# A change to a kernel

A Trainium2 kernel in raw Bass for eight cores. Each change is traced through the code before it is run; then its result is given, and at the end why.

## The inputs

From the reference program:

~~~python
D_MODEL = 1024
BATCH = 8
SEQ = 2048
DEPTH = 1
PLE_DIM = 256
D_FF = 2816
CONV_CH = 512
CONV_K = 3
SSM_WIDTH = 512
SSM_GROUP = 16
SSM_GROUPS = SSM_WIDTH // SSM_GROUP
SSM_STATE = 64
ALPHA = (2.0 * DEPTH) ** 0.25
BETA = (8.0 * DEPTH) ** -0.25
LN_EPS = 1e-5
IN_COLS = 3 * CONV_CH + SSM_WIDTH + 2 * D_MODEL
def setup_inputs(seed: int = 0) -> dict:
    key = jax.random.key(seed)
    ks = jax.random.split(key, 40)
    f32 = jnp.float32
    nrm = lambda k, shape, s: (jax.random.normal(k, shape, f32) * s)
    L = DEPTH
    def gain(k):
        return 1.0 + nrm(k, (L, D_MODEL), 0.01)
    def bias(k, n=D_MODEL):
        return nrm(k, (L, n), 0.01)
    n_idx = jnp.arange(SSM_STATE, dtype=f32)
    lam_re = -0.5 + nrm(ks[20], (L, SSM_GROUPS, SSM_STATE), 0.01)
    lam_im = math.pi * n_idx[None, None, :] + nrm(ks[21], (L, SSM_GROUPS, SSM_STATE), 0.01)
    log_step = jax.random.uniform(ks[22], (L, SSM_GROUPS), f32,
                                  math.log(0.001), math.log(0.1))
    return {
        "x": jax.random.normal(ks[0], (BATCH, SEQ, D_MODEL), f32),
        "p": jax.random.normal(ks[1], (DEPTH, BATCH, SEQ, PLE_DIM), f32),
        "ffn1_w_in": nrm(ks[2], (L, D_MODEL, 2 * D_FF), D_MODEL ** -0.5),
        "ffn1_w_out": nrm(ks[3], (L, D_FF, D_MODEL), BETA * D_FF ** -0.5),
        "ln1_g": gain(ks[4]),
        "ln1_b": bias(ks[5]),
        "mix_w_in": nrm(ks[6], (L, D_MODEL, IN_COLS), D_MODEL ** -0.5),
        "conv_w": nrm(ks[7], (L, CONV_K, CONV_CH), CONV_K ** -0.5),
        "conv_b": bias(ks[8], CONV_CH),
        "conv_w_out": nrm(ks[9], (L, CONV_CH, D_MODEL), BETA * CONV_CH ** -0.5),
        "ssm_lam_re": lam_re,
        "ssm_lam_im": lam_im,
        "ssm_log_step": log_step,
        "ssm_b_re": nrm(ks[23], (L, SSM_GROUPS, SSM_STATE, SSM_GROUP), (2.0 * SSM_GROUP) ** -0.5),
        "ssm_b_im": nrm(ks[24], (L, SSM_GROUPS, SSM_STATE, SSM_GROUP), (2.0 * SSM_GROUP) ** -0.5),
        "ssm_c_re": nrm(ks[25], (L, SSM_GROUPS, SSM_GROUP, SSM_STATE), (2.0 * SSM_STATE) ** -0.5),
        "ssm_c_im": nrm(ks[26], (L, SSM_GROUPS, SSM_GROUP, SSM_STATE), (2.0 * SSM_STATE) ** -0.5),
        "ssm_d": nrm(ks[27], (L, SSM_GROUPS, SSM_GROUP), 1.0),
        "ssm_w_glu": nrm(ks[28], (L, SSM_WIDTH, 2 * D_MODEL), BETA * SSM_WIDTH ** -0.5),
        "mix_w_out": nrm(ks[29], (L, D_MODEL, D_MODEL), BETA * D_MODEL ** -0.5),
        "ln2_g": gain(ks[10]),
        "ln2_b": bias(ks[11]),
        "ffn2_w_in": nrm(ks[12], (L, D_MODEL, 2 * D_FF), D_MODEL ** -0.5),
        "ffn2_w_out": nrm(ks[13], (L, D_FF, D_MODEL), BETA * D_FF ** -0.5),
        "ln3_g": gain(ks[14]),
        "ln3_b": bias(ks[15]),
        "ple_w_in": nrm(ks[16], (L, PLE_DIM, D_MODEL), BETA * PLE_DIM ** -0.5),
        "ple_w_gate": nrm(ks[17], (L, D_MODEL, D_MODEL), D_MODEL ** -0.5),
        "ln4_g": gain(ks[18]),
        "ln4_b": bias(ks[19]),
    }
~~~

## The kernel

This version passes the check below. Parts that the changes do not touch are left out, as marked.

~~~python
import math
from contextlib import ExitStack
import numpy as np
import concourse.bass as bass
import concourse.mybir as mybir
from concourse.bass_utils import run_bass_kernel_spmd
F32 = mybir.dt.float32
BF16 = mybir.dt.bfloat16
U8 = mybir.dt.uint8
AF = mybir.ActivationFunctionType
ALU = mybir.AluOpType
D = 1024
SEQ = 2048
DFF = 2816
NF = DFF // 128
NJ = NF // 2
PLE = 256
ALPHA = 2.0 ** 0.25
EPS = 1e-5
NCORES = 8
PT_AFTER = (31, 32, 33, 34)
TP_AFTER = (35, 37, 39, 41)
NM = 6
MIX_UNITS = [(ft, th) for ft in range(8) for th in range(2)]
WCH = [(0, 6), (6, 12), (12, 17), (17, 22)]
KB = 1024
def chunk_of(k):
    return [i for i, (a, b) in enumerate(WCH) if a <= k < b][0]
def mixer_order():
    def cc(ct):
        return [("cc", ct, th) for th in range(2)]
    def cb(ct):
        return [("cb", ct, th) for th in range(2)]
    gc = [("gc", ft, th) for ft in range(NM) for th in range(2)]
    out = [("su", s) for s in range(8)] + cc(0) + [("ut", q) for q in range(4)]
    out += cc(1) + cb(0) + [("e", 0)] + cc(2) + cb(1) + [("e", 1)] + cc(3) + cb(2) + [("e", 2)] + cb(3) + [("e", 3)]
    out += gc[:9] + [("y", 0), gc[9], ("y", 1), ("y", 2), gc[10], ("y", 3), ("st", 0), ("st", 1), gc[11]]
    out += [("st", 2), ("st", 3)]
    for ft, th in MIX_UNITS:
        if ft >= NM:
            out.append(("gc", ft, th))
        out += [("gs", ft, th), ("ga", ft, th)]
    return out
def psum_order():
    out = []
    for m in range(2):
        for st in range(2):
            for j in range(NJ):
                for f in (2 * j, 2 * j + 1):
                    for th in range(2):
                        out.append(("f", m, st, f, th))
                        if m == 0 and st == 0 and 2 * f + th in PT_AFTER:
                            out.append(("pt", PT_AFTER.index(2 * f + th)))
                        if m == 0 and st == 0 and 2 * f + th in TP_AFTER:
                            out.append(("tp", TP_AFTER.index(2 * f + th)))
            for s in range(9):
                if s < 8:
                    out.append(("o", m, st, s))
                if s > 0:
                    out.append(("t", m, 1 + 2 * st, s - 1))
            if st == 0:
                out += [(k[0], m) + k[1:] for k in mixer_order()]
                for s in range(10):
                    if s < 8:
                        out.append(("mo", m, s))
                    if s > 1:
                        out.append(("t", m, 2, s - 2))
        out += [("pg", m, 0)]
        for s in range(8):
            out += [("pg", m, s + 1)] * (s < 7) + [("pe", m, s)]
    return out
PSN = {k: i for i, k in enumerate(psum_order())}
def weight_order():
    out = []
    for m in range(2):
        for st in range(2):
            out += [("f", m, st, j) for j in range(NJ)]
            if st == 0:
                out += [("su", m), ("cc", m, 0), ("cb", m), ("cc", m, 1)] + [("gc", m, q) for q in range(3)]
                out += [("gs", m, q) for q in range(3)] + [("gc", m, 3), ("gs", m, 3)]
        out += [("pg", m, hf) for hf in range(2)]
    return out
WKEYS = weight_order()
WN = {k: i for i, k in enumerate(WKEYS)}
def last_use_of_weights(key):
# ... lines 86 to 97 left out
    return ("pg", key[1], 7)
def tile_no(m, ln, s):
    return (m * 4 + ln) * 8 + s
def build_program():
    nc = bass.Bass("TRN2", target_bir_lowering=False)
    es = ExitStack()
    def din(name, shape):
        return nc.dram_tensor(name, list(shape), F32, kind="ExternalInput").ap()
# ... lines 106 to 109 left out
    wo_d = [din("ffn%d_w_out" % i, (128, NF, D)) for i in (1, 2)]
    lng_d = [din("ln%d_g" % i, (1, D)) for i in range(1, 5)]
    lnb_d = [din("ln%d_b" % i, (1, D)) for i in range(1, 5)]
    mcc_d = din("mix_w_cc_ch", (2, 128, 4096))
    msu_d = din("mix_w_su", (128, 4096))
# ... lines 115 to 124 left out
    cs_d = nc.dram_tensor("phasors", [128, 2, 16, 128], F32).ap()
    out_d = nc.dram_tensor("out", [SEQ, D], F32, kind="ExternalOutput").ap()
    OFF = {}
    cur = 0
    for name, nbytes in (("X", 32 * KB), ("XT", 16 * KB), ("GB", 8 * KB), ("R1", 44 * KB), ("R2", 44 * KB),
                         ("R3", 24 * KB), ("S5C", 24 * KB), ("MISC", 16000)):
        OFF[name] = cur
        cur += nbytes
    arena = es.enter_context(nc.sbuf_tensor("arena", [128, cur], U8))
    def view(off, dtype, shape):
        n = 1
        for s in shape:
            n *= s
        a = arena[:, off:off + n * (4 if dtype == F32 else 2)].bitcast(dtype)
        if len(shape) == 1:
            return a
        names = " ".join("d%d" % i for i in range(len(shape)))
        kw = {"d%d" % i: shape[i] for i in range(len(shape) - 1)}
        return a.rearrange("p (%s) -> p %s" % (names, names), **kw)
    mo = OFF["MISC"]
    def misc(shape, dtype=F32):
        nonlocal mo
        n = 1
        for s in shape:
            n *= s
        v = view(mo, dtype, shape)
        mo = (mo + n * (4 if dtype == F32 else 2) + 63) // 64 * 64
        return v
    R1o, R2o = OFF["R1"], OFF["R2"]
    X = view(OFF["X"], F32, [8, 1024])
    XT = view(OFF["XT"], BF16, [8, 1024])
    GB = view(OFF["GB"], F32, [2, 1024])
    H = view(R1o, BF16, [NF, 1024])
    WOUT = view(R2o, BF16, [NF, 1024])
    WS = [view(OFF["R3"] + 8 * KB * i, BF16, [4096]) for i in range(3)]
    WS8 = [w.rearrange("p (k c) -> p k c", k=8) for w in WS]
    TOEP = view(OFF["S5C"], BF16, [32, 128])
    PT = view(OFF["S5C"] + 8 * KB, BF16, [32, 2, 64])
    QB = view(OFF["S5C"] + 16 * KB, BF16, [16, 2, 128])
    CSP = view(OFF["S5C"], F32, [2, 16, 129])
    IDF = misc([128])
    IDB = misc([128], BF16)
    XBo = mo
    MASK4 = misc([512])
    PWR = misc([2, 16, 8])
    mo = max(mo, XBo + 4 * KB)
    XB = [view(XBo + 2 * KB * i, BF16, [1024]) for i in range(2)]
    CW = misc([4, 4])
    VH = misc([2, 4, 2])
    SC = misc([16, 2])
    RHO = misc([16])
    P128 = misc([2, 16])
    CT = misc([2, 16, 2])
    DSK = misc([32])
    LNS = [misc([6]) for _ in range(2)]
    HALFPI = misc([1])
    ZZ1o = mo
    SM = misc([22, 16])
    PW = misc([2, 16, 9])
    mo = ZZ1o + 4160
    TO = mo
    TMPA = [misc([512]) for _ in range(2)]
# ... lines 187 to 189 left out
    MHALF = misc([1])
    assert mo <= OFF["MISC"] + 16000
    GBs = view(OFF["GB"], F32, [6, 16, 16])
    PN = view(OFF["X"], F32, [16, 2, 128])
    QN = view(OFF["X"] + 16 * KB, F32, [16, 2, 128])
    PNB = view(OFF["X"] + 16 * KB, BF16, [16, 2, 128])
    TMASK = view(OFF["X"] + 24 * KB, F32, [2, 4, 128])
    TA = view(R2o, F32, [16, 128])
    (LR, LI, LS, DT, AA, TH, MAG, ZR, ZI, T1, T2, T3, T4,
     AR, DEN, WR, WI, ER, NI, IR, II) = [SM[:, i, :] for i in range(21)]
    CS = view(R1o, F32, [2, 16, 128])
    SU4 = view(R1o + 16 * KB, BF16, [32, 8, 16])
    UT = view(R1o + 24 * KB, BF16, [32, 128])
    V = view(R1o + 32 * KB, F32, [16, 2, 128])
    TR = [view(R1o + 48 * KB + 4 * KB * i, F32, [4, 2, 128]) for i in range(2)]
    SBF = view(R1o + 56 * KB, BF16, [16, 2, 128])
    CBZ = view(R1o + 64 * KB, BF16, [4, 1024])
    VV = [view(R1o + 72 * KB + 5 * KB * i, F32, [10, 128]) for i in range(2)]
    ZZ = [view(R1o + 82 * KB, F32, [8, 128]), view(ZZ1o, F32, [8, 128])]
    M1 = [view(R1o + o * KB, F32, [1024]) for o in (16, 20, 72, 76, 80, 84)]
    WMO = view(R1o, BF16, [8, 1024])
    MT = [view(R1o + 24 * KB + 4 * KB * i, F32, [2, 512]) for i in range(2)]
    MG = view(R1o + 32 * KB, BF16, [8, 1024])
    STM = view(R1o + 48 * KB, BF16, [8, 512])
    ST_ = view(R1o + 56 * KB, BF16, [4, 1024])
    WPI = view(R1o + 24 * KB, BF16, [2, 1024])
    PTT = view(R1o + 8 * KB, BF16, [2, 1024])
    EEp = [view(R1o + 12 * KB + 4 * KB * i, F32, [1024]) for i in range(2)]
    T0 = view(TO, F32, [1024])
    T_LN = [[T0, T0], [T0, view(R1o + 16 * KB, F32, [1024])], [T0, T0],
            [view(R1o + 20 * KB, F32, [1024]), view(R1o + 28 * KB, F32, [1024])]]
    PSALL = es.enter_context(nc.psum_tensor("psall", [128, 4096], F32))
    def bank(key, h=0):
        b = 2 * (PSN[key] % 4) + h
        return PSALL[:, 512 * b:512 * b + 512]
    def pair(key):
        b = 2 * (PSN[key] % 4)
        return PSALL[:, 512 * b:512 * b + 1024]
    def sem(name):
        return es.enter_context(nc.semaphore(name))
    s_full = sem("psum_full")
    s_free = [sem("psum_free%d" % i) for i in range(4)]
    s_x = [sem("x_loaded%d" % i) for i in range(8)]
# ... lines 233 to 242 left out
    s_cs = [sem("phasors_stored"), sem("phasors_loaded")]
    s_pw = sem("scratch_free")
    s_const = sem("constants")
    s_idf = sem("masks")
    s_v = sem("dve_steps")
    s_a = sem("act_steps")
    s_sq = sem("square_done")
    s_var = sem("variance_done")
    s_z4 = sem("ple_sum_done")
    s_rstd = sem("rstd_done")
    s_y = sem("ln_done")
    s_xb = sem("xb_cast")
    s_ptan = sem("pro_act")
    s_ptdv = sem("pro_dve")
    s_tm = sem("mixer_tmp")
    s_sbf = sem("sbf_done")
    s_silu = sem("silu_done")
    s_sig = sem("sigmoid_done")
    s_conv = sem("conv_done")
    s_z0 = sem("conv_first_term")
    def full(eng, key):
        eng.wait_ge(s_full, PSN[key] + 1)
    def free(ins, key):
        ins.then_inc(s_free[PSN[key] % 4], 1)
    def wait_freed(eng, key):
        eng.wait_ge(s_free[PSN[key] % 4], PSN[key] // 4 + 1)
    x_v = x_d.rearrange("(m c s) d -> m c s d", m=2, s=8)
    o_v = out_d.rearrange("(m c s) d -> m c s d", m=2, s=8)
    def sp_program(sp):
# ... lines 272 to 280 left out
        for m in range(2):
            for ln in range(4):
                if ln == 1:
                    if m == 0:
                        sp.wait_ge(s_cs[0], 16)
                    full(sp, ("o", m, 0, 7))
                    sp.dma_start(out=CS, in_=cs_d).then_inc(s_cs[1], 16)
                if m > 0 or ln > 0:
                    sp.wait_ge(s_y, tile_no(m, ln, 0))
                sp.dma_start(out=GB[:, 0, :], in_=lng_d[ln][0].partition_broadcast(128)).then_inc(s_gb, 16)
                sp.dma_start(out=GB[:, 1, :], in_=lnb_d[ln][0].partition_broadcast(128)).then_inc(s_gb, 16)
            for s in range(8):
                sp.wait_ge(s_y, tile_no(m, 3, s) + 1)
                sp.dma_start(out=o_v[m, :, s, :], in_=X[:, s, :]).then_inc(s_out[s], 16)
                if m == 0:
# ... lines 296 to 299 left out
    def pool_program(pool):
# ... lines 301 to 306 left out
        def slot_of(key):
            n = WN[key]
            if n >= 3:
                full(pool, last_use_of_weights(WKEYS[n - 3]))
            return n % 3
        def load(key, src):
            i = slot_of(key)
            n = 3072 if key[0] == "gc" else 4096
            pool.dma_start(out=WS[i][:, 0:n], in_=src).then_inc(s_ws[i], 16)
        def load_wout(st, ci):
            a, b = WCH[ci]
            pool.dma_start(out=WOUT[:, a:b, :], in_=wo_d[st][:, a:b, :]).then_inc(s_wo[ci], 16)
        def load_xt(m, th):
            pool.dma_start(out=XT[:, :, th * 512:(th + 1) * 512],
                           in_=xt_d[m, th].rearrange("p (k c) -> p k c", k=8)).then_inc(s_xt[th], 16)
        def rstd(m, ln, s):
            n = tile_no(m, ln, s)
            st = LNS[n % 2]
            pool.wait_ge(s_var, n + 1)
            pool.tensor_tensor(st[:, 5:6], st[:, 3:4], MHALF, ALU.pow).then_inc(s_rstd, 1)
# ... lines 327 to 331 left out
        for m in range(2):
            for st in range(2):
                for j in range(NJ):
                    if j + 3 < NJ:
                        load(("f", m, st, j + 3), wi_d[st][j + 3])
                    if j % 2 == 0 and j < 8:
                        if j == 0 and st == 0 and m == 1:
                            full(pool, ("o", 0, 1, 7))
                        if j == 0 and st == 1:
                            full(pool, ("mo", m, 7))
                        ci = j // 2 if m + st > 0 else (1, 2, 3, 0)[j // 2]
                        if m + st == 0 and ci == 0:
                            pool.wait_ge(s_ptdv, 2)
                        load_wout(st, ci)
# ... lines 346 to 374 left out
            for s in range(8):
                if m == 0 and s % 4 == 3:
                    full(pool, ("pg", 0, s))
                    load_xt(1, s // 4)
                if m == 0 and s == 7:
                    for j in (1, 2):
                        load(("f", 1, 0, j), wi_d[0][j])
                rstd(m, 3, s)
    def pe_program(pe):
        order = iter(psum_order())
        def take(key):
            assert next(order) == key, key
            n = PSN[key]
            if n >= 4:
                pe.wait_ge(s_free[n % 4], n // 4)
        def weights(key):
            i = WN[key] % 3
            pe.wait_ge(s_ws[i], 16 * (WN[key] // 3 + 1))
            return i
        def transposes(m, ln, s):
            key = ("t", m, ln, s)
            n = tile_no(m, ln - 1, s)
            pe.wait_ge(s_xb, 24 * m + 8 * (ln - 1) + s + 1)
            take(key)
            psb = bank(key).bitcast(BF16)
            for k in range(8):
                ins = pe.transpose(psb[:, k * 128:(k + 1) * 128], XB[n % 2][:, k * 128:(k + 1) * 128], IDB)
            ins.then_inc(s_full, 1)
        def ffn(m, st):
            for j in range(NJ):
                w = WS8[weights(("f", m, st, j))]
                for fl in range(2):
                    for th in range(2):
                        key = ("f", m, st, 2 * j + fl, th)
                        if j == 0 and fl == 0 and st == 0:
                            pe.wait_ge(s_xt[th], 16 * (m + 1))
                        if j == 0 and fl == 0 and st == 1:
                            for i in range(4):
                                wait_freed(pe, ("t", m, 2, 4 * th + i))
                        take(key)
                        for h in range(2):
                            for k in range(8):
                                ins = pe.matmul(bank(key, h), lhsT=w[:, k, 256 * h + fl * 128:256 * h + fl * 128 + 128],
                                                rhs=XT[:, k, th * 512:(th + 1) * 512], start=k == 0, stop=k == 7)
                        ins.then_inc(s_full, 1)
                        u = 4 * j + 2 * fl + th
                        if m == 0 and st == 0 and u in PT_AFTER:
                            tables_pt(PT_AFTER.index(u))
                        if m == 0 and st == 0 and u in TP_AFTER:
                            tables_tp(TP_AFTER.index(u))
            for s in range(9):
                if s < 8:
                    key = ("o", m, st, s)
                    take(key)
                    for h in range(2):
                        for k in range(NF):
                            if s % 4 == 0 and h == 0:
                                wait_freed(pe, ("f", m, st, k, s // 4))
                            if s == 0 and h == 0 and k in (0, 6, 12, 17):
                                pe.wait_ge(s_wo[chunk_of(k)], 16 * (2 * m + st + 1))
                            ins = pe.matmul(bank(key, h), lhsT=H[:, k, s * 128:(s + 1) * 128],
                                            rhs=WOUT[:, k, h * 512:(h + 1) * 512], start=k == 0, stop=k == NF - 1)
                    ins.then_inc(s_full, 1)
                if s > 0:
                    transposes(m, 1 + 2 * st, s - 1)
        def tables_pt(q):
            if q == 0:
                pe.wait_ge(s_ptdv, 1)
            take(("pt", q))
            for i in range(8):
                gp, ri = 4 * q + i // 2, i % 2
                ins = pe.transpose(pair(("pt", q))[:, i * 128:(i + 1) * 128], PN[:, gp, ri, :], IDF)
            ins.then_inc(s_full, 1)
        def tables_tp(q):
            if q == 0:
                pe.wait_ge(s_ptan, 5)
            take(("tp", q))
            for par in range(2):
                sl = slice(par * 64, (par + 1) * 64)
                for gpl in range(4):
                    gp = 4 * q + gpl
                    for ri in range(2):
                        ins = pe.matmul(bank(("tp", q), par)[:, gpl * 128:(gpl + 1) * 128], lhsT=PNB[sl, gp, ri, :],
                                        rhs=QB[sl, gp, ri, :], start=ri == 0, stop=ri == 1)
            ins.then_inc(s_full, 1)
        def mixer(m):
            for key in mixer_order():
                kind, full_key = key[0], (key[0], m) + key[1:]
                b0, b1 = bank(full_key, 0), bank(full_key, 1)
                if kind == "su":
                    s = key[1]
                    w = WS8[weights(("su", m))]
                    wait_freed(pe, ("t", m, 1, s))
                    take(full_key)
                    for k in range(8):
                        ins = pe.matmul(b0, lhsT=XT[:, k, s * 128:(s + 1) * 128], rhs=w[:, k, :],
                                        start=k == 0, stop=k == 7)
                elif kind == "cc":
                    ct, th = key[1:]
                    w = WS8[weights(("cc", m, ct // 2))]
                    take(full_key)
                    for h in range(2):
                        c0 = 256 * h + (ct % 2) * 128
                        for k in range(8):
                            ins = pe.matmul(bank(full_key, h), lhsT=w[:, k, c0:c0 + 128],
                                            rhs=XT[:, k, th * 512:(th + 1) * 512], start=k == 0, stop=k == 7)
                elif kind == "cb":
                    ct, th = key[1:]
                    w = WS8[weights(("cb", m))]
                    take(full_key)
                    for k in range(8):
                        ins = pe.matmul(b0, lhsT=w[:, k, ct * 128:(ct + 1) * 128],
                                        rhs=XT[:, k, th * 512:(th + 1) * 512], start=k == 0, stop=k == 7)
                elif kind == "ut":
                    q = key[1]
                    if q == 0:
                        for s in range(4, 8):
                            wait_freed(pe, ("su", m, s))
                    take(full_key)
                    psb = b0.bitcast(BF16)
                    for gl in range(8):
                        ins = pe.transpose(psb[:, gl * 128:(gl + 1) * 128],
                                           SU4[:, 8 * q + gl, :, :].rearrange("p s j -> p (s j)"), IDB)
                elif kind == "e":
                    q = key[1]
                    wait_freed(pe, ("ut", m, q))
                    take(full_key)
                    for gpl in range(4):
                        for par in range(2):
# ... lines 504 to 508 left out
                elif kind == "gc":
# ... lines 510 to 513 left out
                    wco = w[:, 1024:1536].rearrange("p (k c) -> p k c", k=4)
                    if ft == 0 and th == 0:
                        for i in range(4):
                            wait_freed(pe, ("cb", m, 2 + i // 2, i % 2))
                    take(full_key)
                    for k in range(8):
                        pe.matmul(b0, lhsT=wgc[:, k, :], rhs=XT[:, k, hs], start=k == 0, stop=k == 7)
                    for k in range(4):
                        ins = pe.matmul(b1, lhsT=wco[:, k, :], rhs=CBZ[:, k, hs], start=k == 0, stop=k == 3)
                elif kind == "y":
                    q = key[1]
                    pe.wait_ge(s_sbf, 4 * m + q + 1)
                    take(full_key)
                    for par in range(2):
                        sl = slice(par * 64, (par + 1) * 64)
                        for gpl in range(4):
                            gp = 4 * q + gpl
                            g = 2 * gp + par
                            o = bank(full_key, par)[:, gpl * 128:(gpl + 1) * 128]
                            pe.matmul(o, lhsT=UT[:, g, :], rhs=TOEP[:, g, :], start=True, stop=False)
                            for ri in range(2):
                                ins = pe.matmul(o, lhsT=SBF[sl, gp, ri, :], rhs=QB[sl, gp, ri, :],
                                                start=False, stop=ri == 1)
                elif kind == "st":
                    kt = key[1]
                    wait_freed(pe, ("y", m, kt))
                    take(full_key)
                    psb = b0.bitcast(BF16)
                    for t in range(8):
                        ins = pe.transpose(psb[:, t * 128:(t + 1) * 128], STM[:, t, kt * 128:(kt + 1) * 128], IDB)
                elif kind == "gs":
                    ft, th = key[1:]
# ... lines 546 to 549 left out
                    wgb = w[:, 1536:2048].rearrange("p (k c) -> p k c", k=4)
                    take(full_key)
                    for k in range(8):
                        pe.matmul(b0, lhsT=wgs[:, k, :], rhs=XT[:, k, hs], start=k == 0, stop=k == 7)
                    if ft == 0 and th == 0:
                        for kt in range(4):
                            wait_freed(pe, ("st", m, kt))
                    for k in range(4):
                        ins = pe.matmul(b1, lhsT=wgb[:, k, :], rhs=ST_[:, k, hs], start=k == 0, stop=k == 3)
                else:
                    take(full_key)
                    for k in range(4):
                        ins = pe.matmul(b0, lhsT=wga[:, k, :], rhs=ST_[:, k, hs], start=k == 0, stop=k == 3)
                ins.then_inc(s_full, 1)
            pe.wait_ge(s_wmo, 16 * (m + 1))
            for s in range(10):
                if s < 8:
                    key = ("mo", m, s)
                    if s % 4 == 0:
                        pe.wait_ge(s_tm, 16 * m + 15 + s // 4)
                    take(key)
                    for h in range(2):
                        for k in range(8):
                            ins = pe.matmul(bank(key, h), lhsT=MG[:, k, s * 128:(s + 1) * 128],
                                            rhs=WMO[:, k, h * 512:(h + 1) * 512], start=k == 0, stop=k == 7)
                    ins.then_inc(s_full, 1)
                if s > 1:
                    transposes(m, 2, s - 2)
        def ple(m):
            sl = [weights(("pg", m, 0)), weights(("pg", m, 1))]
            def gate(s):
                wait_freed(pe, ("t", m, 3, s))
                key = ("pg", m, s)
                take(key)
                for hf in range(2):
                    for k in range(8):
                        ins = pe.matmul(bank(key, hf), lhsT=XT[:, k, s * 128:(s + 1) * 128],
                                        rhs=WS8[sl[hf]][:, k, :], start=k == 0, stop=k == 7)
                ins.then_inc(s_full, 1)
            gate(0)
            for s in range(8):
                if s < 7:
                    gate(s + 1)
                if s == 0:
                    pe.wait_ge(s_p, 16 * (m + 1))
                    pe.wait_ge(s_wpi, 16 * (m + 1))
                key = ("pe", m, s)
                take(key)
                for hf in range(2):
                    for kt in range(2):
                        ins = pe.matmul(bank(key, hf), lhsT=PTT[:, kt, s * 128:(s + 1) * 128],
                                        rhs=WPI[:, kt, hf * 512:(hf + 1) * 512], start=kt == 0, stop=kt == 1)
                ins.then_inc(s_full, 1)
        pe.wait_ge(s_idf, 2)
        pe.wait_ge(s_const, 2)
        for m in range(2):
            ffn(m, 0)
            mixer(m)
            ffn(m, 1)
            ple(m)
    def act_program(act):
        def evac_t(m, ln, s):
            key = ("t", m, ln, s)
            full(act, key)
            free(act.activation(out=XT[:, :, s * 128:(s + 1) * 128],
                                in_=bank(key).bitcast(BF16).rearrange("p (a b) -> p a b", a=8), func=AF.Copy), key)
        def square(m, l, s, src_key):
            n = tile_no(m, l, s)
            if src_key is None:
                act.wait_ge(s_z4, 8 * m + s + 1)
            else:
                wait_freed(act, src_key)
            if s >= 2 and l < 3:
                full(act, ("t", m, l + 1, s - 2))
            act.activation(out=XB[n % 2], in_=X[:, s, :], func=AF.Square, accum_out=LNS[n % 2][:, 4:5]).then_inc(s_sq, 1)
        def cast(m, l, s):
            n = tile_no(m, l, s)
            act.wait_ge(s_y, n + 1)
            act.activation(out=XB[n % 2], in_=X[:, s, :], func=AF.Copy).then_inc(s_xb, 1)
        def tables_pt(q):
            key = ("pt", q)
            full(act, key)
            if q == 0:
                act.wait_ge(s_cs[0], 16)
            for i in range(4):
                gp = 4 * q + i
                ins = act.activation(out=PT[:, 2 * gp:2 * gp + 2, :, :],
                                     in_=pair(key)[:, i * 256:(i + 1) * 256].rearrange(
                                         "p (ri par n) -> p par ri n", ri=2, par=2), func=AF.Copy)
            free(ins, key)
        def tables_cast(i):
            if i < 2:
                act.wait_ge(s_ptdv, 2)
                act.activation(out=QB[:, 8 * i:8 * i + 8], in_=QN[:, 8 * i:8 * i + 8], func=AF.Copy).then_inc(s_ptan, 1)
            else:
                act.wait_ge(s_ptan, 4)
                for h in range(2):
                    ins = act.activation(out=PNB[:, 8 * h:8 * h + 8], in_=PN[:, 8 * h:8 * h + 8], func=AF.Copy)
                ins.then_inc(s_ptan, 1)
        def ffn(m, st):
            for f in range(NF):
                for th in range(2):
                    u = 2 * f + th
                    if m == 0 and st == 0 and u == 1:
                        act.wait_ge(s_par, 16)
                        act.activation(out=DT, in_=LS, func=AF.Exp).then_inc(s_ptan, 1)
                    if m == 0 and st == 0 and u == 2:
                        act.wait_ge(s_v, 2)
                        act.activation(out=MAG, in_=AA, func=AF.Exp)
                        act.activation(out=RHO, in_=AA, func=AF.Exp, scale=8.0)
                        act.activation(out=ER, in_=AA, func=AF.Exp, scale=-8.0)
                        act.activation(out=ZI, in_=TH, func=AF.Sin, scale=1.0 / 32)
                        act.activation(out=ZR, in_=TH, func=AF.Sin, scale=1.0 / 32, bias=HALFPI).then_inc(s_ptan, 1)
                    key = ("f", m, st, f, th)
                    full(act, key)
                    if u >= 2:
                        wait_freed(act, ("f", m, st, (u - 2) // 2, th))
                    act.activation(out=TMPA[u % 2], in_=bank(key, 0), func=AF.Silu).then_inc(s_silu, 1)
                    if m == 0 and st == 0 and u in PT_AFTER:
                        tables_pt(PT_AFTER.index(u))
                        if u - PT_AFTER[0] < 3:
                            tables_cast(u - PT_AFTER[0])
            for s in range(8):
                square(m, 2 * st, s, ("o", m, st, s))
                if s > 0:
                    evac_t(m, 1 + 2 * st, s - 1)
                cast(m, 2 * st, s)
            evac_t(m, 1 + 2 * st, 7)
        def mixer(m):
            for key in mixer_order():
                kind, full_key = key[0], (key[0], m) + key[1:]
                b0, b1 = bank(full_key, 0), bank(full_key, 1)
                if kind == "su":
                    full(act, full_key)
                    free(act.activation(out=SU4[:, :, key[1], :], in_=b0.rearrange("p (g j) -> p g j", g=32),
                                        func=AF.Copy), full_key)
                elif kind == "cc":
                    ct, th = key[1:]
                    u = 2 * ct + th
                    full(act, full_key)
                    if u >= 2:
                        wait_freed(act, ("cc", m, ct - 1, th))
                    act.activation(out=TMPA[th], in_=b1, func=AF.Copy).then_inc(s_silu, 1)
                    if th == 1:
                        wait_freed(act, ("cc", m, ct, 0))
                        wait_freed(act, ("cc", m, ct, 1))
                        if ct >= 2:
                            wait_freed(act, ("cb", m, ct - 2, 0))
                            wait_freed(act, ("cb", m, ct - 2, 1))
                        if m == 0 and ct == 0:
                            act.wait_ge(s_bc, 48)
                        v = VV[ct % 2]
                        act.activation(out=v[:, 0:2, 1:128], in_=v[:, 8:10, 0:127], func=AF.Copy)
                        act.activation(out=v[:, 0:2, 0], in_=VH[:, m, ct, :], func=AF.Copy)
                        if m == 0:
                            act.activation(out=VH[:, 1, ct, :], in_=v[:, 8:10, 127], func=AF.Copy).then_inc(s_a, 1)
                            act.wait_ge(s_a, ct + 1)
                        act.activation(out=ZZ[ct % 2], in_=v[:, 2:10, :], func=AF.Identity,
                                       bias=CW[:, ct, 3:4], scale=CW[:, ct, 2:3]).then_inc(s_z0, 1)
                elif kind == "ut":
                    q = key[1]
                    full(act, full_key)
                    free(act.activation(out=UT[:, 8 * q:8 * q + 8, :].rearrange("p a b -> p (a b)"),
                                        in_=b0.bitcast(BF16), func=AF.Copy), full_key)
                elif kind == "gc":
                    ft, th = key[1:]
# ... lines 716 to 720 left out
                    else:
                        act.wait_ge(s_tm, 16 * m + 2 * ft + th - 1)
                    act.activation(out=TMPA[th], in_=b0, func=AF.Tanh, scale=0.5).then_inc(s_sig, 1)
                elif kind == "y":
                    q = key[1]
# ... lines 726 to 728 left out
                    for par in range(2):
                        ins = act.activation(
                            out=STM[:, :, 128 * q:128 * q + 128].rearrange("p t (g two i) -> p two g t i", two=2, i=16)[:, par],
                            in_=bank(full_key, par).rearrange("p (g t i) -> p g t i", g=4, t=8),
                            func=AF.Gelu_apprx_tanh)
                    free(ins, full_key)
                elif kind == "st" and key[1] % 2 == 0:
                    full(act, full_key)
                    if key[1] == 0:
                        full(act, ("y", m, 3))
                    free(act.activation(out=ST_[:, key[1], :], in_=b0.bitcast(BF16), func=AF.Copy), full_key)
                elif kind == "gs":
                    u = 2 * key[1] + key[2]
                    full(act, full_key)
                    if u >= 2:
                        act.wait_ge(s_tm, 16 * m + u - 1)
                    free(act.activation(out=MT[u % 2], in_=pair(full_key).rearrange("p (a b) -> p a b", a=2),
                                        func=AF.Tanh, scale=0.5), full_key)
            for s in range(8):
                square(m, 1, s, ("mo", m, s))
                if s > 1:
                    evac_t(m, 2, s - 2)
                if s > 0:
                    cast(m, 1, s - 1)
            cast(m, 1, 7)
            evac_t(m, 2, 6)
            evac_t(m, 2, 7)
        def ple(m):
            def gate(s):
                key = ("pg", m, s)
                full(act, key)
                if s >= 2:
                    act.wait_ge(s_z4, 8 * m + s - 1)
                free(act.activation(out=EEp[s % 2], in_=pair(key), func=AF.Sigmoid), key)
            gate(0)
            for s in range(8):
                if s < 7:
                    gate(s + 1)
                square(m, 3, s, None)
# ... lines 768 to 773 left out
    def dve_program(dve):
        nv = 0
        def chain(ins):
            nonlocal nv
            ins.then_inc(s_v, 1)
            nv += 1
            dve.wait_ge(s_v, nv)
        def tt(o, a, b, op):
            chain(dve.tensor_tensor(o, a, b, op))
        def ts(o, a, s1, s2, op0, op1=None):
            if s2 is None:
                chain(dve.tensor_scalar(o, a, s1, None, op0))
            else:
                chain(dve.tensor_scalar(o, a, s1, s2, op0, op1))
        def cp(o, a):
            chain(dve.tensor_copy(o, a))
        def ln_sum(m, l, s, src, src_key, scal, eps):
            n = tile_no(m, l, s)
            st = LNS[n % 2]
            t = T_LN[l][s % 2]
# ... lines 794 to 802 left out
            else:
                free(ins, src_key)
                wait_freed(dve, src_key)
            ts(st[:, 1:2], st[:, 0:1], -1.0 / 1024, None, ALU.mult)
# ... lines 807 to 815 left out
        def ln_out(m, l, s):
            n = tile_no(m, l, s)
            dve.wait_ge(s_rstd, n + 1)
            dve.scalar_tensor_tensor(out=X[:, s, :], in0=T_LN[l][s % 2], scalar=LNS[n % 2][:, 5:6], in1=GB[:, 1, :],
                                     op0=ALU.mult, op1=ALU.add).then_inc(s_y, 1)
        def prologue():
# ... lines 822 to 826 left out
            def square(n):
                for _ in range(n):
                    tt(T1, ZR, ZR, ALU.mult)
                    tt(T2, ZI, ZI, ALU.mult)
                    tt(T3, ZR, ZI, ALU.mult)
                    tt(ZR, T1, T2, ALU.subtract)
                    ts(ZI, T3, 2.0, None, ALU.mult)
            def unit_length():
                tt(T1, ZR, ZR, ALU.mult)
                tt(T2, ZI, ZI, ALU.mult)
                tt(T1, T1, T2, ALU.add)
                ts(T1, T1, -0.5, 1.5, ALU.mult, ALU.add)
                tt(ZR, ZR, T1, ALU.mult)
                tt(ZI, ZI, T1, ALU.mult)
            def cmul(orr, oi, ar, ai, br, bi, t1, t2):
                tt(orr, ar, br, ALU.mult)
                tt(t1, ai, bi, ALU.mult)
                tt(orr, orr, t1, ALU.subtract)
                tt(oi, ar, bi, ALU.mult)
                tt(t2, ai, br, ALU.mult)
                tt(oi, oi, t2, ALU.add)
            def doubling(tab, n, t):
                br = tab[:, 0, :, n:n + 1].broadcast_to([128, 16, n])
                bi = tab[:, 1, :, n:n + 1].broadcast_to([128, 16, n])
                cmul(tab[:, 0, :, n + 1:2 * n + 1], tab[:, 1, :, n + 1:2 * n + 1],
                     tab[:, 0, :, 1:n + 1], tab[:, 1, :, 1:n + 1], br, bi, t, t)
# ... lines 853 to 909 left out
            def wide(x):
                return x.unsqueeze(2).broadcast_to([128, 16, 16])
# ... lines 912 to 915 left out
            def v4(ap):
                return ap.rearrange("p g (s j) -> p g s j", s=8)
            def pw_b(pw, ri):
                return pw[:, ri, :, :].unsqueeze(3).broadcast_to([128, 16, 8, 16])
            def bc_b(x):
                return x.unsqueeze(2).broadcast_to([128, 16, 8, 16])
# ... lines 922 to 924 left out
            PWQ = PW[:, :, :, 1:9]
# ... lines 926 to 951 left out
        def tables_tp(q):
            key = ("tp", q)
            full(dve, key)
            msk = MASK4.rearrange("p (a b) -> p a b", a=4).unsqueeze(1).broadcast_to([128, 2, 4, 128])
            tt(TMASK, pair(key).rearrange("p (a b c) -> p a b c", a=2, b=4), msk, ALU.mult)
            for gpl in range(4):
                for par in range(2):
                    g = 2 * (4 * q + gpl) + par
                    ins = dve.scalar_tensor_tensor(out=TOEP[:, g, :], in0=IDF, scalar=DSK[:, g:g + 1],
                                                   in1=TMASK[:, par, gpl, :], op0=ALU.mult, op1=ALU.add)
            free(ins, key)
            wait_freed(dve, key)
        def ffn(m, st):
            steps = prologue() if m == 0 and st == 0 else iter(())
            for f in range(NF):
                for th in range(2):
                    u = 2 * f + th
                    key = ("f", m, st, f, th)
                    full(dve, key)
                    dve.wait_ge(s_silu, (2 * m + st) * 44 + 8 * (m + st) + u + 1)
                    free(dve.tensor_tensor(H[:, f, th * 512:(th + 1) * 512], TMPA[u % 2], bank(key, 1), ALU.mult), key)
                    next(steps, None)
                    if m == 0 and st == 0 and u == PT_AFTER[0] - 1:
                        assert next(steps, "end") == "end"
                    if m == 0 and st == 0 and u in TP_AFTER:
                        tables_tp(TP_AFTER.index(u))
            for s in range(8):
                ln_sum(m, 2 * st, s, pair(("o", m, st, s)), ("o", m, st, s), 2 * ALPHA, EPS4)
                ln_out(m, 2 * st, s)
        def rotate_in(m, q):
# ... lines 982 to 989 left out
            tt(TR[0], e, cr, ALU.mult)
            free(dve.tensor_tensor(TR[1], e, ci, ALU.mult), key)
            wait_freed(dve, key)
            tt(V[:, g4, 0, :], TR[0][:, :, 0, :], TR[1][:, :, 1, :], ALU.add)
# ... lines 994 to 999 left out
        def rotate_out(m, q):
            g4 = slice(4 * q, 4 * q + 4)
            cr = CS[:, 0, g4, 1:128].unsqueeze(2).broadcast_to([128, 4, 2, 127])
            ci = CS[:, 1, g4, 1:128].unsqueeze(2).broadcast_to([128, 4, 2, 127])
            v = V[:, g4, :, 0:127]
            t0, t1 = TR[0][:, :, :, 0:127], TR[1][:, :, :, 0:127]
            tt(t0, v, cr, ALU.mult)
            tt(t1, v, ci, ALU.mult)
            cp(SBF[:, g4, :, 0], SC[:, g4, :])
            tt(SBF[:, g4, 0, 1:128], t0[:, :, 0, :], t1[:, :, 1, :], ALU.subtract)
            dve.tensor_tensor(SBF[:, g4, 1, 1:128], t0[:, :, 1, :], t1[:, :, 0, :], ALU.add).then_inc(s_sbf, 1)
            dve.wait_ge(s_sbf, 4 * m + q + 1)
        def carry(m):
            last = V[:, :, :, 127]
            tt(CT[:, 0], last, P128[:, 0, :].unsqueeze(2).broadcast_to([128, 16, 2]), ALU.mult)
            tt(CT[:, 1], last, P128[:, 1, :].unsqueeze(2).broadcast_to([128, 16, 2]), ALU.mult)
            tt(SC[:, :, 0], CT[:, 0, :, 0], CT[:, 1, :, 1], ALU.subtract)
            tt(SC[:, :, 1], CT[:, 0, :, 1], CT[:, 1, :, 0], ALU.add)
        def conv(m, ct):
            v, z = VV[ct % 2], ZZ[ct % 2]
            for th in range(2):
                wait_freed(dve, ("cc", m, ct, th))
            dve.wait_ge(s_z0, 4 * m + ct + 1)
            for r, k in ((1, 1), (0, 0)):
                chain(dve.scalar_tensor_tensor(out=z, in0=v[:, r:r + 8, :], scalar=CW[:, ct, k:k + 1], in1=z,
                                               op0=ALU.mult, op1=ALU.add))
        def mixer(m):
            for key in mixer_order():
                kind, full_key = key[0], (key[0], m) + key[1:]
                b0, b1 = bank(full_key, 0), bank(full_key, 1)
                if kind == "cc":
                    ct, th = key[1:]
                    full(dve, full_key)
                    dve.wait_ge(s_silu, (2 * m + 1) * 44 + 8 * m + 2 * ct + th + 1)
                    free(dve.tensor_tensor(VV[ct % 2][:, 2 + 4 * th:6 + 4 * th, :], b0.rearrange("p (a b) -> p a b", a=4),
                                           TMPA[th].rearrange("p (a b) -> p a b", a=4), ALU.mult), full_key)
                elif kind == "e":
                    rotate_in(m, key[1])
                elif kind == "cb":
                    ct, th = key[1:]
                    if ct == 0 and th == 0:
                        conv(m, 0)
                    full(dve, full_key)
                    free(dve.tensor_tensor(CBZ[:, ct, th * 512:(th + 1) * 512], b0,
                                           ZZ[ct % 2][:, 4 * th:4 * th + 4, :].rearrange("p a b -> p (a b)"), ALU.mult), full_key)
                    if th == 1 and ct < 3:
                        conv(m, ct + 1)
                elif kind == "gc":
                    ft, th = key[1:]
                    full(dve, full_key)
                    dve.wait_ge(s_sig, 16 * m + 2 * ft + th + 1)
                    if ft < NM:
                        o = M1[ft][:, th * 512:(th + 1) * 512]
                    else:
                        o = TMPA[th]
                    free(dve.scalar_tensor_tensor(out=o, in0=TMPA[th], scalar=1.0, in1=b1, op0=ALU.add, op1=ALU.mult),
                         full_key)
                    if ft < 4 and th == 1:
                        rotate_out(m, ft)
                    if ft == 3 and th == 1:
                        carry(m)
                elif kind == "st" and key[1] % 2 == 1:
                    full(dve, full_key)
                    if key[1] == 1:
                        full(dve, ("y", m, 3))
                    free(dve.tensor_copy(ST_[:, key[1], :], b0.bitcast(BF16)), full_key)
                elif kind == "ga":
                    ft, th = key[1:]
                    t2, t3 = MT[(2 * ft + th) % 2][:, 0, :], MT[(2 * ft + th) % 2][:, 1, :]
                    wait_freed(dve, ("gs", m, ft, th))
                    full(dve, full_key)
                    free(dve.scalar_tensor_tensor(out=t3, in0=t3, scalar=1.0, in1=b0, op0=ALU.add, op1=ALU.mult), full_key)
                    wait_freed(dve, full_key)
                    chain(dve.scalar_tensor_tensor(out=t2, in0=t2, scalar=1.0, in1=t3, op0=ALU.add, op1=ALU.mult))
                    m1 = M1[ft][:, th * 512:(th + 1) * 512] if ft < NM else TMPA[th]
                    wait_freed(dve, ("gc", m, ft, th))
                    dve.scalar_tensor_tensor(out=MG[:, ft, th * 512:(th + 1) * 512], in0=m1, scalar=2.0, in1=t2,
                                             op0=ALU.mult, op1=ALU.add).then_inc(s_tm, 1)
            for s in range(8):
                ln_sum(m, 1, s, pair(("mo", m, s)), ("mo", m, s), 4 * ALPHA, EPS16)
                if s > 0:
                    ln_out(m, 1, s - 1)
            ln_out(m, 1, 7)
        def ple(m):
            for s in range(8):
                key = ("pe", m, s)
                full(dve, key)
                wait_freed(dve, ("pg", m, s))
                free(dve.tensor_tensor(EEp[s % 2], pair(key), EEp[s % 2], ALU.mult), key)
                wait_freed(dve, key)
                ln_sum(m, 3, s, EEp[s % 2], None, ALPHA, EPS1)
                if s > 0:
                    ln_out(m, 3, s - 1)
            ln_out(m, 3, 7)
# ... lines 1094 to 1102 left out
        dve.wait_ge(s_idf, 2)
        dve.tensor_copy(IDB, IDF).then_inc(s_const, 1)
        for m in range(2):
            ffn(m, 0)
# ... lines 1107 to 1116 left out
_NC_CACHE = {}
def kernel(**inputs):
# ... lines 1119 to 1123 left out
    def rows(a):
        return a.reshape(-1, 128, a.shape[1]).transpose(1, 0, 2)
    def flat(a, lead):
        return np.ascontiguousarray(a).reshape(a.shape[:lead] + (-1,))
    def by_state(a):
        return a.reshape((16, 2, 64) + a.shape[2:]).transpose((1, 2, 0) + tuple(range(3, a.ndim + 1))).reshape(
            (128, 16) + a.shape[2:])
# ... lines 1131 to 1142 left out
    def per_ft(parts, q):
        return np.concatenate([flat(a[:, :, c0 + 128 * ft:c0 + 128 * ft + 128], 1) for ft in (2 * q, 2 * q + 1)
                               for a, c0 in parts], axis=1)
# ... lines 1146 to 1154 left out
    shared["ssm_d"] = np.ascontiguousarray(np.tile(f["ssm_d"].T, (8, 1)))
# ... lines 1156 to 1169 left out
~~~

## The check

Each version is built for the chip and then run in the instruction-level simulator with its race detector on. The run must end, and the outputs must be finite and agree with the reference within bounds. A version can fail by a data race, a semaphore race, a deadlock, NaN or inf, wrong values, a read of memory that it has not written, or a refusal by the build. The simulator fills memory that was never written with NaN and refuses most reads of bytes that still belong to an earlier tile.

## Change 1, to the kernel above

~~~diff
--- before.py
+++ after.py
@@ -53,18 +53,10 @@
                             out.append(("pt", PT_AFTER.index(2 * f + th)))
                         if m == 0 and st == 0 and 2 * f + th in TP_AFTER:
                             out.append(("tp", TP_AFTER.index(2 * f + th)))
-            for s in range(9):
-                if s < 8:
-                    out.append(("o", m, st, s))
-                if s > 0:
-                    out.append(("t", m, 1 + 2 * st, s - 1))
+            out += [("o", m, st, s) for s in range(8)]
             if st == 0:
                 out += [(k[0], m) + k[1:] for k in mixer_order()]
-                for s in range(10):
-                    if s < 8:
-                        out.append(("mo", m, s))
-                    if s > 1:
-                        out.append(("t", m, 2, s - 2))
+                out += [("mo", m, s) for s in range(8)]
         out += [("pg", m, 0)]
         for s in range(8):
             out += [("pg", m, s + 1)] * (s < 7) + [("pe", m, s)]
@@ -252,6 +244,7 @@
     s_rstd = sem("rstd_done")
     s_y = sem("ln_done")
     s_xb = sem("xb_cast")
+    s_tt = [sem("tile_transposed%d" % i) for i in range(8)]
     s_ptan = sem("pro_act")
     s_ptdv = sem("pro_dve")
     s_tm = sem("mixer_tmp")
@@ -391,15 +384,8 @@
             i = WN[key] % 3
             pe.wait_ge(s_ws[i], 16 * (WN[key] // 3 + 1))
             return i
-        def transposes(m, ln, s):
-            key = ("t", m, ln, s)
-            n = tile_no(m, ln - 1, s)
-            pe.wait_ge(s_xb, 24 * m + 8 * (ln - 1) + s + 1)
-            take(key)
-            psb = bank(key).bitcast(BF16)
-            for k in range(8):
-                ins = pe.transpose(psb[:, k * 128:(k + 1) * 128], XB[n % 2][:, k * 128:(k + 1) * 128], IDB)
-            ins.then_inc(s_full, 1)
+        def transposed(m, ln, s):
+            pe.wait_ge(s_tt[s], 16 * (3 * m + ln))
         def ffn(m, st):
             for j in range(NJ):
                 w = WS8[weights(("f", m, st, j))]
@@ -410,7 +396,7 @@
                             pe.wait_ge(s_xt[th], 16 * (m + 1))
                         if j == 0 and fl == 0 and st == 1:
                             for i in range(4):
-                                wait_freed(pe, ("t", m, 2, 4 * th + i))
+                                transposed(m, 2, 4 * th + i)
                         take(key)
                         for h in range(2):
                             for k in range(8):
@@ -422,7 +408,7 @@
                             tables_pt(PT_AFTER.index(u))
                         if m == 0 and st == 0 and u in TP_AFTER:
                             tables_tp(TP_AFTER.index(u))
-            for s in range(9):
+            for s in range(8):
                 if s < 8:
                     key = ("o", m, st, s)
                     take(key)
@@ -435,8 +421,6 @@
                             ins = pe.matmul(bank(key, h), lhsT=H[:, k, s * 128:(s + 1) * 128],
                                             rhs=WOUT[:, k, h * 512:(h + 1) * 512], start=k == 0, stop=k == NF - 1)
                     ins.then_inc(s_full, 1)
-                if s > 0:
-                    transposes(m, 1 + 2 * st, s - 1)
         def tables_pt(q):
             if q == 0:
                 pe.wait_ge(s_ptdv, 1)
@@ -464,7 +448,7 @@
                 if kind == "su":
                     s = key[1]
                     w = WS8[weights(("su", m))]
-                    wait_freed(pe, ("t", m, 1, s))
+                    transposed(m, 1, s)
                     take(full_key)
                     for k in range(8):
                         ins = pe.matmul(b0, lhsT=XT[:, k, s * 128:(s + 1) * 128], rhs=w[:, k, :],
@@ -562,7 +546,7 @@
                         ins = pe.matmul(b0, lhsT=wga[:, k, :], rhs=ST_[:, k, hs], start=k == 0, stop=k == 3)
                 ins.then_inc(s_full, 1)
             pe.wait_ge(s_wmo, 16 * (m + 1))
-            for s in range(10):
+            for s in range(8):
                 if s < 8:
                     key = ("mo", m, s)
                     if s % 4 == 0:
@@ -573,12 +557,10 @@
                             ins = pe.matmul(bank(key, h), lhsT=MG[:, k, s * 128:(s + 1) * 128],
                                             rhs=WMO[:, k, h * 512:(h + 1) * 512], start=k == 0, stop=k == 7)
                     ins.then_inc(s_full, 1)
-                if s > 1:
-                    transposes(m, 2, s - 2)
         def ple(m):
             sl = [weights(("pg", m, 0)), weights(("pg", m, 1))]
             def gate(s):
-                wait_freed(pe, ("t", m, 3, s))
+                transposed(m, 3, s)
                 key = ("pg", m, s)
                 take(key)
                 for hf in range(2):
@@ -608,11 +590,6 @@
             ffn(m, 1)
             ple(m)
     def act_program(act):
-        def evac_t(m, ln, s):
-            key = ("t", m, ln, s)
-            full(act, key)
-            free(act.activation(out=XT[:, :, s * 128:(s + 1) * 128],
-                                in_=bank(key).bitcast(BF16).rearrange("p (a b) -> p a b", a=8), func=AF.Copy), key)
         def square(m, l, s, src_key):
             n = tile_no(m, l, s)
             if src_key is None:
@@ -620,12 +597,14 @@
             else:
                 wait_freed(act, src_key)
             if s >= 2 and l < 3:
-                full(act, ("t", m, l + 1, s - 2))
+                act.wait_ge(s_tt[s - 2], 16 * (3 * m + l + 1))
             act.activation(out=XB[n % 2], in_=X[:, s, :], func=AF.Square, accum_out=LNS[n % 2][:, 4:5]).then_inc(s_sq, 1)
         def cast(m, l, s):
             n = tile_no(m, l, s)
             act.wait_ge(s_y, n + 1)
             act.activation(out=XB[n % 2], in_=X[:, s, :], func=AF.Copy).then_inc(s_xb, 1)
+            act.wait_ge(s_xb, 24 * m + 8 * l + s + 1)
+            act.dma_start_transpose(out=XT[:, :, s * 128:(s + 1) * 128], in_=XB[n % 2]).then_inc(s_tt[s], 16)
         def tables_pt(q):
             key = ("pt", q)
             full(act, key)
@@ -671,10 +650,7 @@
                             tables_cast(u - PT_AFTER[0])
             for s in range(8):
                 square(m, 2 * st, s, ("o", m, st, s))
-                if s > 0:
-                    evac_t(m, 1 + 2 * st, s - 1)
                 cast(m, 2 * st, s)
-            evac_t(m, 1 + 2 * st, 7)
         def mixer(m):
             for key in mixer_order():
                 kind, full_key = key[0], (key[0], m) + key[1:]
@@ -746,13 +722,9 @@
                                         func=AF.Tanh, scale=0.5), full_key)
             for s in range(8):
                 square(m, 1, s, ("mo", m, s))
-                if s > 1:
-                    evac_t(m, 2, s - 2)
                 if s > 0:
                     cast(m, 1, s - 1)
             cast(m, 1, 7)
-            evac_t(m, 2, 6)
-            evac_t(m, 2, 7)
         def ple(m):
             def gate(s):
                 key = ("pg", m, s)
~~~

### Trace

1. The hunks in diff order.
   - `psum_order`: all `t` keys go, so `PSN` numbers shift. `o` and `mo` become plain runs of eight.
   - New `s_tt`, eight semaphores, one per tile index `s`.
   - PE: `transposes` is replaced by `transposed(m, ln, s)`, a wait on `s_tt[s]` for `16 * (3 * m + ln)`. It is used in `ffn` (first `f` of st 1), `su` and `gate`.
   - PE loops after `o` and `mo` lose their transpose calls.
   - ACT: `evac_t` and all its calls go. `square` now waits on `s_tt[s - 2]`.
   - ACT: `cast` waits on its own `s_xb`, then issues `act.dma_start_transpose` from `XB[n % 2]` into `XT[:, :, s * 128:(s + 1) * 128]`, with +16 on `s_tt[s]`.

2. PSUM numbering. Do PE and the list still agree? For m 0, st 0 the list gives 44 `f` keys with the 4 `pt` and 4 `tp` keys inserted, so `o` 0..7 are numbers 52..59. PE takes in the same order, and `assert next(order) == key` checks it. `su` 0 is number 60, bank pair 0, and `take` asks `s_free[0]` for 15. The frees of numbers 0, 4, ..., 56 make 15. The last of these is `o` 4, freed by DVE in `ln_sum`. Each number in the printed sections is still freed once, so the count holds.

3. `s_tt` values. In `cast(m, l, s)` the DMA for layer l is increment number 3m + l + 1 on `s_tt[s]`, with l in 0, 1, 2. The first trip, m 0 l 0, reaches 16 and `transposed(0, 1, s)` asks 16. For m 0 l 2 it reaches 48 and `transposed(0, 3, s)` asks 48. For m 1 l 0 it reaches 64, and 16 * (3 + 1) = 64. The last, m 1 l 2, is 96 and 16 * 6 = 96. `square` at layer l asks 16 * (3m + l + 1), the same layer's tile s - 2. The counts are consistent.

4. Can two increments of one `s_tt[s]` be in flight together? The next DMA on `s_tt[s]` is a layer later. Between them PE waits in `su` (all eight), in the first `f` keys of st 1 (0..3 for th 0, 4..7 for th 1), or in `gate(s)`, and ACT's next `cast` on that index follows an `o` or `mo` result that PE issues later. Increments are therefore separated by a wait.

5. Operands of the transpose. The source is SBUF bf16, 128 partitions by 1024, and the destination is SBUF XT, `[128, 8, 128]`. The Trainium skill's page on DMA bandwidth and descriptors asks for a 2-byte dtype, a partition count that is a multiple of 16, an SBUF destination, 32-byte alignment and issue from SP or ACT. Each XT slice starts at a multiple of 256 bytes. XB starts at `XBo` plus 0 or 2 KiB, where `mo` is rounded to 64. One element (c, k*128 + p) belongs at [p, k, c], which is what the PE transposes delivered; the exact folding by this instruction is not stated by the Trainium skill. The printed transposes all come from ACT, so there is one stream.

6. Does the DMA read XB before the cast has landed? `.then_inc(s_xb, 1)` is followed by `act.wait_ge(s_xb, 24 * m + 8 * l + s + 1)`. For m 0 l 0 s 0 this is 1; for m 1 l 2 s 7 it is 24 + 16 + 8 = 48, equal to the 48 casts. Closed.

7. Does the DMA overwrite XT while PE still reads it? `cast(m, 0, 0)` waits `s_y`, which follows DVE's `ln_sum` on `o` 0, which PE issues after all `f` matmuls. For layer 1, `mo` comes after every `gc` and `gs`. For layer 2, `o` of st 1 comes after its `f` keys. Readers after the write wait through `transposed`: `su` on each s, then `cc`, `cb`, `gc` follow in PE order. Pool's `load_xt(1, s // 4)` follows `pg` 3 and 7, which waited for tiles 0..3 and 0..7. XT is ordered.

8. XB reuse inside a layer. Tile s and tile s + 2 share a slot. `square` for s = 2 waits `s_tt[0]`, for s = 7 waits `s_tt[5]`. In layer 1 `cast(m, 1, s - 1)` comes after `square(s)`, and these use opposite slots, so `cast(s)` after `square(s)` on the same slot stays fine. This leaves DMAs 6 and 7 of each layer with no ACT wait.

9. XB reuse across layers, layer 0 to 1. `square(m, 1, 0)` rewrites XB[0], which DMA 6 of layer 0 reads. It waits for `mo` 0 to be freed; PE passed `transposed(m, 1, 6)` and 7 in `su`. Closed. Layer 1 to 2: PE passed all eight `transposed(m, 2, ...)` before `o` of st 1. Closed.

10. Layer 2 to 3, in `ple`. Which wait covers DMAs 6 and 7? ACT runs `gate(0)`, `gate(1)`, then `square(m, 3, 0, None)`. Its waits are `full` on `pg` 0 and 1 and `act.wait_ge(s_z4, 8 * m + s + 1)`; the `s_tt` wait is skipped, since `l < 3` is false. n = (m * 4 + 3) * 8, even, so XB[0] is written. DMA 6 of layer 2 has n = (m * 4 + 2) * 8 + 6, also even, and reads XB[0].

11. What stands behind `s_z4` = 8m + 1? DVE sums after `pe` 0. PE's order is `gate(0)`, `gate(1)`, `pe` 0, so PE has waited only `transposed(m, 3, 0)` and `transposed(m, 3, 1)`. `transposed(m, 3, 6)` is in `gate(6)`, five gates later. All waits on `s_tt` are added by the diff, so the left-out lines hold none. Formerly `evac_t(m, 3, 6)` and `evac_t(m, 3, 7)`, in ACT order before `ple`, waited on the PE transposes and closed this.

12. Does queue order help? The same page of the Trainium skill says that issue on one queue does not order completion, and that only the full semaphore increment shows it; in any case tiles 0 and 1 were issued before 6. So the Square write to XB[0] and DMA 6's read of it are unordered. `square(m, 3, 1)` on XB[1] stands the same against DMA 7, covered only by `gate(7)` while PE has passed `gate(2)`. Both halves m repeat it.

13. Weighing: PSUM numbering, `s_tt` counts and XT ordering close, and no cycle appears, since PE waits only on DMAs whose casts depend on earlier PE work. The instruction's folding leaves a small risk of refusal or wrong values. The missing order between DMAs 6 and 7 of layer 2 and the first two squares of `ple` is in the code on every schedule, though time may separate them in practice. The forecast is a data race on XB.

Verdict before the run: it fails with a data race (chance of passing: 13 in 100).

### Result

The version failed with a data race.

~~~text
RaceCondition: Single-core race (core 0)
WRITE(arena) without proper synchronization with prior op READ(arena) that updates tile_transposed6 to 48, but this WRITE only waited on tile_transposed6 >= 32. The prior op is SDMA packets on HWDGE queue of Activation (qActDynamicHW) engines 0,1,2,3,4,5,6,7,8,9,10,11,12,13,14,15 (#22 on engine 0).
Prior Instruction I-8746 : ACT DmaTransposeAnt out=[dt.bfloat16@arena_set+17152:[[106304, 128], [1024, 8], [1, 128]]] in=[dt.bfloat16@arena_set+98688:[[106304, 128], [1, 1024]]] tile_src_rows=16 tile_src_cols=128  update:S[tile_transposed6]+=16
Current Instruction I-8759 : ACT Activation out=[dt.bfloat16@arena_set+98688:[[106304, 128], [1, 1024]], dt.float32@arena_set+50580:[[53152, 128], [1, 1]]] in=[dt.float32@arena_set:[[53152, 128], [1, 1024]], 0, 1, 0] func=ActivationFunctionType.Square  update:S[square_done]++1
~~~

## Trying a fix

Steps 10 to 12 found this fault. I-8746 is tile 6's layer 2 transpose, the read of XB[0] that takes tile_transposed6 to 48; I-8759 is `square(0, 3, 0, None)`, ordered only behind layer 1's 32. A repair can supply ACT waits for tiles 6 and 7 before squares 0 and 1, in both halves.

~~~diff
--- before.py
+++ after.py
@@ -599,4 +599,6 @@
             if s >= 2 and l < 3:
                 act.wait_ge(s_tt[s - 2], 16 * (3 * m + l + 1))
+            if s < 2 and l == 3:
+                act.wait_ge(s_tt[s + 6], 16 * (3 * m + 3))
             act.activation(out=XB[n % 2], in_=X[:, s, :], func=AF.Square, accum_out=LNS[n % 2][:, 4:5]).then_inc(s_sq, 1)
         def cast(m, l, s):
~~~

For m 0 the new waits ask 48 and for m 1 they ask 96, the totals that the layer 2 transposes give. ACT issued those DMAs before `ple`, so no cycle arises. Tiles 4 and 5 were awaited by squares 6 and 7 of layer 2, so later squares are covered. What remains is the folding of the transpose, whose values the first run never compared, and anything hidden in the second half. Passing is likely. Chance of passing: 81 in 100.

The patched version passed the check.

The run confirms that the two waits close the reported race and that, in the simulator, nothing else fails in either half, the transpose's values included; the patched version was not run on a chip. The patch cures the fault: it adds the missing order for `XB[0]` and `XB[1]` and keeps the DMA transposes. Each added wait holds ACT at one of the first two squares of `ple`, and with it what follows in ACT's stream, until the DMA that reads the slot is complete.

## Why change 1 failed

The deciding rule is in the Trainium skill's DMA page: only the full semaphore increment shows completion. In the passing kernel `evac_t(m, 3, 6)` and `evac_t(m, 3, 7)` made ACT wait for the PE transposes before `ple`, so the guard `l < 3` was enough. Nothing orders these accesses on a chip either; whether they collide there is not run.

The trace in hindsight. The forecast was right. Steps 10 to 12 decided it and hold: slot parity, then what stands behind `s_z4`, then queue order.

The second pair named in step 12, `square(m, 3, 1)` on `XB[1]` against DMA 7, is not in the message; the added wait covers it with `s_tt[7]`, so the patched version lacks it.

Step 5's doubt about the folding of the transpose is settled for the simulator by the patched version's pass, which keeps that instruction; a chip is not run. Step 11 argued soundly that left-out lines hold no wait on `s_tt`, as that list is new in the diff.

To carry over. When a PE transpose with an evacuation wait becomes an asynchronous DMA transpose, check for each source slot that its next writer is ordered after that DMA's read, for example by its own wait for the full count or through an engine that has made that wait, above all for the last tiles of a layer where the next layer's guard is skipped.
